# A change to a kernel

A Trainium2 kernel in Tile. Each change is traced through the code before it is run; then its result is given, and at the end why.

## The inputs

From the reference program:

~~~python
D_MODEL = 1024
BATCH = 1
SEQ = 512
DEPTH = 1
D_RNN = D_MODEL
N_LRU_BLOCKS = 16
LRU_BLOCK = D_RNN // N_LRU_BLOCKS
CONV_WIDTH = 4
LRU_C = 8.0
N_HEADS = 16
HEAD_DIM = 64
N_KV_GROUPS = 4
HEADS_PER_GROUP = N_HEADS // N_KV_GROUPS
D_ATTN = N_HEADS * HEAD_DIM
D_KV = N_KV_GROUPS * HEAD_DIM
CMP_LEN = 32
CMP_STRIDE = 16
CMP_HIDDEN = 256
SEL_LEN = 64
SEL_TOPK = 16
WINDOW = 512
Q_BLOCK = 64
FORCE_SCORE = 1e4
R_SEL = SEL_LEN // CMP_STRIDE
R_CMP = CMP_LEN // CMP_STRIDE
ALIBI_MAX_BIAS = 8.0
D_FF = 2816
D_PLE = 256
NORM_EPS = 1e-6
_IN_SIZES = (D_RNN, D_RNN, D_ATTN, D_KV, D_KV, D_KV, D_KV, D_KV, D_KV, 3 * N_HEADS, D_MODEL, D_MODEL)
D_IN = sum(_IN_SIZES)
IN_SPLITS = tuple(int(c) for c in np.cumsum(_IN_SIZES)[:-1])
DEPTH_2 = 2
CTX_LEN = 256
GRID_W = 64
N_HEADS_2 = 8
N_KV_HEADS = 2
GQA = N_HEADS_2 // N_KV_HEADS
ATTN_WIDTH = N_HEADS_2 * HEAD_DIM
KV_WIDTH = N_KV_HEADS * HEAD_DIM
WINDOW_2 = 128
ATTN_BLOCK = 128
ATTN_SCALE = HEAD_DIM ** -0.5
CHUNK = 128
def setup_inputs(seed=0):
    out = dict(first_inputs(seed))
    for name, value in second_inputs(seed + 1).items():
        if name != "x":
            out[name + "_2"] = value
    return out
def setup_inputs(seed=0):
    import zlib
    import numpy as np
    out = dict(_drawn_inputs(seed))
    spreads = {}
    factors = {'lru_ba': 7.438,
     'lru_bx': 5.674,
     'cmp_pos_k': 26.358,
     'cmp_pos_v': 3.229,
     'ple_b_gate': 23.205,
     'attn_sink_2': 46.497,
     'gm_bs_2': 23.555,
     'b_rg_2': 5.25,
     'b_re_2': 15.719,
     'ctx_2': 3.009}
    for name, (base, spread) in spreads.items():
        noise = np.random.default_rng([zlib.crc32(name.encode()), seed]).standard_normal(out[name].shape)
        drawn = base * np.exp(spread * noise) if base else spread * noise
        out[name] = jnp.asarray(drawn.astype(out[name].dtype))
    for name, factor in factors.items():
        out[name] = (out[name] * factor).astype(out[name].dtype)
    return out
~~~

## The kernel

This version passes the check below. Parts that the changes do not touch are left out, as marked.

~~~python
import functools
import math
import types
from contextlib import ExitStack
from itertools import chain
import numpy as np
import concourse.bass as bass
import concourse.tile as tile
from concourse import mybir
from concourse.bass import ds
F32 = mybir.dt.float32
F32R = mybir.dt.float32r
# ... lines 13 to 16 left out
OP = mybir.AluOpType
AX = mybir.AxisListType
PSUM = bass.MemoryType.PSUM
S, D, T4 = 512, 1024, 4
# ... lines 21 to 28 left out
def constants():
# ... lines 30 to 44 left out
    cos, sin = np.cos(ang).astype(np.float32), np.sin(ang).astype(np.float32)
    c["cos"] = np.stack([cos, cos], -2).reshape(128, 4, 64)
    c["sin"] = np.stack([-sin, sin], -2).reshape(128, 4, 64)
    j = np.arange(384)[None, :]
    c["band"] = np.where((j >= p) & (j <= p + 256), 0.0, BIG).astype(np.float32)
# ... lines 50 to 61 left out
class Stream:
# ... lines 63 to 65 left out
    def raw(self, c):
        if c < len(self.aps) and c not in self.raws:
            self.raws[c] = self.k.wload(self.aps[c], 8, 256)
    def half(self, c, h):
        if c < self.nsplit and (c, h) not in self.done:
            k = self.k
            self.raw(c)
# ... lines 73 to 81 left out
    def take(self, c, h):
        c += self.base
        self.raw(c + 1)
# ... lines 85 to 88 left out
class Kern:
# ... lines 90 to 94 left out
    def nm(self, s):
        self.n += 1
        return f"{s}_{self.n}"
# ... lines 98 to 100 left out
    def rsqrt(self, pool, v, scale, eps):
        nc = self.nc
        n = v.shape[-1]
        w = pool.tile([128, n], F32, name=self.nm("rq"), tag="rq", bufs=2)
        nc.vector.tensor_scalar(w, v, scale, eps, op0=OP.mult, op1=OP.add)
        s = pool.tile([128, n], I32, name=self.nm("rs"), tag="rs", bufs=2)
        nc.vector.tensor_scalar(s, w.bitcast(I32), 1, None, op0=OP.logical_shift_right)
        y = pool.tile([128, n], F32, name=self.nm("ry"), tag="ry", bufs=4)
        nc.vector.tensor_scalar(y.bitcast(I32), s, -1.0, float(0x5F3759DF), op0=OP.mult, op1=OP.add)
        t = pool.tile([128, n], F32, name=self.nm("rt"), tag="rt", bufs=2)
        c = 1.0
        for _ in range(3):
            if n == 1:
                nc.vector.scalar_tensor_tensor(t, y, w, y, op0=OP.mult, op1=OP.mult)
            else:
                nc.vector.tensor_tensor(t, y, w, op=OP.mult)
                nc.vector.tensor_tensor(t, t, y, op=OP.mult)
            nc.vector.scalar_tensor_tensor(y, t, -3.0 * c * c, y, op0=OP.add, op1=OP.mult)
            c = -2.0 * c ** 3
        nc.vector.tensor_scalar(y, y, 1.0 / c, None, op0=OP.mult)
        return y
# ... lines 122 to 127 left out
    def split(self, hi, lo, src):
        self.nc.scalar.activation(hi, src, AF.Copy)
        self.nc.vector.tensor_tensor(lo, src, hi.bitcast(F32), op=OP.subtract)
    def wload(self, ap, kt, cols):
        raw = self.wraw.tile([128, kt, cols], F32, name=self.nm("wr"), tag="wr")
        d = self.nc.sync.dma_start(raw, ap.rearrange("(k p) c -> p k c", p=128))
# ... lines 134 to 136 left out
        return raw
    def wchunk(self, ap, kt, cols, pool=None, raw=None):
        raw = self.wload(ap, kt, cols) if raw is None else raw
# ... lines 140 to 142 left out
        for k in range(0, kt, step):
            hi = pool.tile([128, step, cols], F32R, name=self.nm("wh"), tag="wh")
            lo = pool.tile([128, step, cols], F32R, name=self.nm("wl"), tag="wl")
            self.split(hi, lo, raw[:, k:k + step, :])
            out += [(hi[:, q, :], lo[:, q, :]) for q in range(step)]
        return out
    def run(self):
        nc, tc, a = self.nc, self.tc, self.a
        with ExitStack() as st:
# ... lines 152 to 155 left out
            self.small = st.enter_context(tc.tile_pool(name="small", bufs=2))
# ... lines 157 to 160 left out
            self.dram = st.enter_context(tc.tile_pool(name="dram", bufs=1, space=bass.MemoryType.DRAM))
            self.modd = [self.dram.tile([2, 6 * D], F32, name=f"modd{l}") for l in range(2)]
            self.first_block()
            self.second_block()
    def open_split(self):
        self.wsps = ExitStack()
        self.wsp = self.wsps.enter_context(self.tc.tile_pool(name="wsp", bufs=3, side="right"))
    def open_psum(self):
        self.pps = ExitStack()
        self.pp = self.pps.enter_context(self.tc.tile_pool(name="pp", bufs=3, space=PSUM))
# ... lines 171 to 181 left out
        r.src, r.dst, r.p2, r.p = {64: v[0], 32: v[2]}, {64: v[1], 32: v[3]}, v[4], v[5]
# ... lines 183 to 188 left out
    def open_work(self):
        tc = self.tc
        w = self.wst = ExitStack()
        self.wraw = w.enter_context(tc.tile_pool(name="wraw", bufs=2))
        self.wsp = w.enter_context(tc.tile_pool(name="wsp", bufs=3))
        self.open_psum()
    VECS2 = [("c_2", 8), ("c_ctx_2", 8), ("conv_w_2", 12), ("gm_bs_2", 8), ("ln2_g_2", 8), ("ln2_b_2", 8),
# ... lines 196 to 198 left out
    def vectors(self, z, engine):
        nc, a = self.nc, self.a
        for vecs in ((self.VECS, self.VECS2)[z],):
# ... lines 202 to 204 left out
            for name, n in vecs:
                src = a[name]
                src = bass.AP(tensor=src.tensor, offset=src.offset, ap=[[128, n], [1, 128]])
# ... lines 208 to 213 left out
    def norm_hT(self, pool, x, gain, hi, lo, work):
        nc = self.nc
        ss = self.small.tile([128, 4], F32, name=self.nm("ss"), tag="ss")
# ... lines 217 to 221 left out
        r = self.rsqrt(self.small, ss, 1.0 / D, 1e-6)
        for i, t in enumerate(xn):
            nc.vector.tensor_scalar(t, x[:, i, :], r[:, i:i + 1], None, op0=OP.mult)
        for j in range(8):
# ... lines 226 to 229 left out
            nc.vector.scalar_tensor_tensor(lo[:, j, :], pt, gain[:, j:j + 1], hi[:, j, :].bitcast(F32),
                                           op0=OP.mult, op1=OP.subtract)
    def first_block(self):
        nc, tc, a = self.nc, self.tc, self.a
        with ExitStack() as st:
# ... lines 235 to 239 left out
            xb = self.st.enter_context(tc.tile_pool(name="xb", bufs=1, side="right"))
# ... lines 241 to 243 left out
        self.rt = self.st.enter_context(tc.tile_pool(name="rt", bufs=1, side="right"))
        self.route_constants(self.rt)
        self.wraw = self.st.enter_context(tc.tile_pool(name="wraw", bufs=2, side="right"))
# ... lines 247 to 251 left out
    def proj(self, w, N=512):
        hh, hl = self.hT
        ps = [self.pp.tile([128, N], F32, name=self.nm("pj"), tag="pp") for _ in range(w[0][0].shape[-1] // 128)]
        for k0 in range(0, 8, 4):
            for m, p_ in enumerate(ps):
# ... lines 257 to 261 left out
    def projg(self, W, c, N):
        hh, hl = self.hT
        ps = [self.pp.tile([128, N], F32, name=self.nm("pj"), tag="pp") for _ in range(2)]
        for h in range(2):
            w = W.take(c, h)
# ... lines 267 to 273 left out
    def fill(self):
        if self.bg is not None:
            next(self.bg, None)
# ... lines 277 to 284 left out
    def mixer(self):
        nc, tc, a = self.nc, self.tc, self.a
        with ExitStack() as st:
            hp = st.enter_context(tc.tile_pool(name="hp", bufs=1))
            hh = hp.tile([128, 8, 512], F32R, name="hh")
            hl = hp.tile([128, 8, 512], F32R, name="hl")
            with tc.tile_pool(name="xp", bufs=1) as xp:
# ... lines 292 to 311 left out
            gwp = gws.enter_context(tc.tile_pool(name="gwp", bufs=1, side="right"))
            for br in ("sl", "w"):
                n = 304 if br == "sl" else 256
                if n > 256:
                    raw = gwp.tile([128, 8, n], F32, name="vgw")
                    for o, c in (("v" + br, slice(0, 256)), ("g", slice(256, n))):
                        src = a["w_in"][:, OFF[o]:OFF[o] + c.stop - c.start]
                        nc.sync.dma_start(raw[:, :, c], src.rearrange("(k p) c -> p k c", p=128))
                    hi = gwp.tile([128, 8, n], F32R, name="vgh")
                    lo = gwp.tile([128, 8, n], F32R, name="vgl")
                    for k in range(0, 8, 4):
                        self.split(hi[:, k:k + 4], lo[:, k:k + 4], raw[:, k:k + 4])
# ... lines 324 to 337 left out
            wk = self.wk = st.enter_context(tc.tile_pool(name="awork", bufs=2))
# ... lines 339 to 342 left out
            for c in range(4):
# ... lines 344 to 347 left out
                for m, ps in enumerate(self.proj(w)):
                    Q = []
                    for s in range(2):
# ... lines 351 to 353 left out
                        nc.vector.scalar_tensor_tensor(q[64:128], src, 0.125, q[0:64].bitcast(F32),
                                                       op0=OP.mult, op1=OP.subtract)
# ... lines 356 to 358 left out
    def keys(self, m):
        nc = self.nc
        KD = {}
        for br in ("sl", "w"):
            (ps,) = self.proj(self.win("k" + br, 128 * m, 128))
            for s in range(2):
# ... lines 365 to 370 left out
                nc.vector.tensor_tensor(kl[0:64], src, own, op=OP.subtract)
                nc.vector.tensor_tensor(kl[64:128], src, own, op=OP.subtract)
                KD[br, 2 * m + s] = (kh, kl)
        return KD
    def compress(self, kp):
# ... lines 376 to 378 left out
        with tc.tile_pool(name="cmp", bufs=1) as cp, tc.tile_pool(name="cpp", bufs=2, space=PSUM) as cpp:
            w1, w2, E = {}, {}, {}
            for kv in ("k", "v"):
# ... lines 382 to 390 left out
                for m, ps in enumerate(self.proj(w)):
# ... lines 392 to 399 left out
            G = {}
            for kv in ("k", "v"):
                ps = cpp.tile([128, 256], F32, name="hp" + kv, tag="hp")
# ... lines 403 to 408 left out
                G[kv] = xs
            for kv in ("k", "v"):
                ps = cpp.tile([128, 2, 128], F32, name="ht" + kv, tag="hp")
                for t in range(2):
                    nc.tensor.transpose(ps[:, t, :], G[kv][:, t * 128:(t + 1) * 128], self.ident)
                hid = cp.tile([128, 2, 128], F32, name="hid" + kv)
                nc.vector.tensor_copy(hid, ps)
                if kv == "k":
                    ps = cpp.tile([64, 128], F32, name="kcp", tag="hp")
# ... lines 418 to 423 left out
                    for s in range(2):
                        nc.vector.scalar_tensor_tensor(kl[s * 64:(s + 1) * 64], ps, 0.5, kh[0:64].bitcast(F32),
                                                       op0=OP.mult, op1=OP.subtract)
                else:
                    ps = cpp.tile([64, 4, 64], F32, name="vcp", tag="hp")
# ... lines 429 to 445 left out
    def pair(self, t, Q, KD):
# ... lines 447 to 464 left out
        nc.vector.tensor_tensor(pc, pc, m8[:, :, :, None].to_broadcast([128, 2, 4, 32]), op=OP.subtract)
# ... lines 466 to 484 left out
        for bi, br in enumerate(("sl", "w")):
            kh, kl = KD[br, g]
            PT = []
            for s in range(2):
                h = 2 * t + s
                B = wk.tile([128, 512], F32, name=self.nm("B"), tag="B")
                nc.gpsimd.tensor_scalar(B, dm, SLOPE[h], None, op0=OP.mult)
                pt_ = wk.tile([128, 4, 512], F32, name=self.nm("PT"), tag="PT", bufs=2)
                for i in range(4):
# ... lines 494 to 501 left out
                    nc.vector.tensor_tensor_reduce(P[:, :n], sc[:, :n], B[:, 384 - 128 * i:512], -1.0, 3.0e38,
# ... lines 503 to 526 left out
    def rnn_vectors(self):
# ... lines 528 to 545 left out
        for _ in range(4):
# ... lines 547 to 567 left out
    def rnn(self, c, yA):
# ... lines 569 to 571 left out
        H, X, G = [], [], []
# ... lines 573 to 585 left out
        for m in range(2):
# ... lines 587 to 589 left out
            G.append(g)
        for m in range(2):
# ... lines 592 to 612 left out
            nc.vector.tensor_mul(h, h, G[m])
# ... lines 614 to 627 left out
    def row(self, pool, name, ap, n=D, engine=None):
        t = pool.tile([128, n], F32, name=self.nm(name), tag=name)
        (engine or self.nc.scalar).dma_start(t, bass.AP(tensor=ap.tensor, offset=ap.offset, ap=[[0, 128], [1, n]]))
        return t
    def mix_out(self, xb):
# ... lines 633 to 637 left out
        with tc.tile_pool(name="wo", bufs=8) as wo, tc.tile_pool(name="mo", bufs=2) as mo, \
                tc.tile_pool(name="po", bufs=2, space=PSUM) as po:
# ... lines 640 to 648 left out
    def norm_add(self, x, o, g, pool):
        nc = self.nc
        t = pool.tile([128, 1024], F32, name=self.nm("nt"), tag="nt")
        ss = self.small.tile([128, 1], F32, name=self.nm("ss"), tag="ss1", bufs=4)
        nc.scalar.activation(t, o, AF.Square, accum_out=ss)
        r = self.rsqrt(self.small, ss, 1.0 / D, 1e-6)
        nc.vector.scalar_tensor_tensor(t, o, r, g, op0=OP.mult, op1=OP.mult)
        nc.vector.tensor_tensor(x, x, t, op=OP.add)
    def ffn(self):
# ... lines 658 to 663 left out
        with ExitStack() as st:
# ... lines 665 to 667 left out
            with ExitStack() as s2:
                hp = s2.enter_context(tc.tile_pool(name="hp2", bufs=1))
                hh = hp.tile([128, 8, 512], F32R, name="h2h")
                hl = hp.tile([128, 8, 512], F32R, name="h2l")
                self.hT = (hh, hl)
                with tc.tile_pool(name="fx", bufs=1) as fx:
                    self.norm_hT(None, x, self.v["norm_ffn_pre"], hh, hl, fx)
                fw = s2.enter_context(tc.tile_pool(name="fw", bufs=2))
                with tc.tile_pool(name="fp", bufs=4, space=PSUM) as fp:
                    keep, self.pp = self.pp, fp
                    self.bg = self.modulation(fw, fp, keep)
                    for c in range(NF // 2):
                        pg = self.proj(self.wchunk(chunk(2 * c), 8, 256, raw=raws.get(2 * c)))
                        T = []
# ... lines 682 to 686 left out
                        pu = self.proj(self.wchunk(chunk(2 * c + 1), 8, 256, raw=raws.get(2 * c + 1)))
# ... lines 688 to 690 left out
                    for _ in self.bg:
# ... lines 692 to 696 left out
            plw = self.pls.enter_context(tc.tile_pool(name="plw", bufs=4, side="right"))
# ... lines 698 to 702 left out
            with tc.tile_pool(name="o2", bufs=1) as o2p, tc.tile_pool(name="mo2", bufs=2) as mo, \
                    tc.tile_pool(name="dp", bufs=4, space=PSUM) as dp:
# ... lines 705 to 710 left out
                def add(i, ps):
                    sm = self.small.tile([128, 1], F32, name=self.nm("ss"), tag="ss1", bufs=4)
                    nc.vector.tensor_tensor(sm, ss[:, i, 0:1], ss[:, i, 1:2], op=OP.add)
                    r = self.rsqrt(self.small, sm, 1.0 / D, 1e-6)
                    for n, o in enumerate((o2[:, i], ps)):
# ... lines 716 to 720 left out
                for n in range(2):
                    po = [dp.tile([128, 512], F32, name=self.nm("dn"), tag="dn") for _ in range(4)]
# ... lines 723 to 736 left out
    def ple(self):
        nc, tc, a = self.nc, self.tc, self.a
        x = self.x
        with self.pls, tc.tile_pool(name="plep", bufs=1) as pl, tc.tile_pool(name="plw1", bufs=4) as plw1, \
                tc.tile_pool(name="plg", bufs=4, space=PSUM) as pg:
# ... lines 742 to 746 left out
            H = []
# ... lines 748 to 751 left out
            def turn(i):
                hi, lo = H[i]
                for h in range(2):
# ... lines 755 to 759 left out
                    nc.vector.tensor_tensor(lo[:, ks], ps, hi[:, ks].bitcast(F32), op=OP.subtract)
# ... lines 761 to 776 left out
            T = []
# ... lines 778 to 792 left out
    def modulation(self, pool, pp, pt_pool):
# ... lines 794 to 797 left out
        for r, n in enumerate(("c_2", "c_ctx_2")):
# ... lines 799 to 822 left out
        for l in range(2):
            for s in range(3):
# ... lines 825 to 827 left out
                for j in range(4):
                    o = ba.offset + s * 2048 + j * 512
                    nc.gpsimd.dma_start(modr[32 * j:32 * j + 2], bass.AP(tensor=ba.tensor, offset=o, ap=[[0, 2], [1, 512]]))
# ... lines 831 to 850 left out
    def mrow(self, pool, l, r, n, tag, engine=None):
        return self.row(pool, tag, self.modd[l][r, n * D:(n + 1) * D], D, engine)
    def second_block(self):
# ... lines 854 to 856 left out
        self.ctxd = self.dram.tile([256, D], F32, name="ctxd")
        self.W = None
        for l in range(2):
            self.layer(l)
    def transposeN(self, src, n, j, tag="pp"):
# ... lines 862 to 865 left out
    def affine_split(self, hi, lo, src, sc, sh, pool):
        nc = self.nc
        t = pool.tile([128, src.shape[-1]], F32, name=self.nm("af"), tag="af", bufs=2)
        nc.scalar.activation(t, src, AF.Identity, scale=sc, bias=sh)
        self.split(hi, lo, t)
    def layer(self, l):
        nc, tc, a = self.nc, self.tc, self.a
        NT = 4 if l else 6
        self.hxd = self.dram.tile([NT * 128, D], F32, name=f"hxd{l}")
        self.yd = self.dram.tile([NT * 256, D], F32, name=f"yd{l}")
        if l:
            self.open_split()
            self.open_psum()
        self.lrs = ExitStack()
        with ExitStack() as st:
            self.kvs = ExitStack()
            kv = self.kvs.enter_context(tc.tile_pool(name="kv", bufs=1, side="right"))
            self.open_route(l, NT, self.lrs.enter_context(tc.tile_pool(name="lr", bufs=1)), kv)
            nk = 768
# ... lines 885 to 913 stand in the diff
            else:
                self.project(c)
                c.hs.close()
                cw = c.st.enter_context(tc.tile_pool(name="cw", bufs=1, side="right"))
                c.wg = cw.tile([128, 8, 36], F32, name="wg1"), cw.tile([128, 2, 36], F32, name="c121")
                self.logit_parts(l, 1, *c.wg)
            self.logit_parts(l, 0, *self.wg)
            self.lws.close()
            if l == 0:
                x = self.open_side(l, 0)
                steps = self.side_input(x)
                with tc.tile_pool(name="po2", bufs=4, space=PSUM) as po:
                    self.side_out(c, po, steps)
            for _ in steps:
                pass
            c.st.close()
            sums.close()
            self.project(x)
            x.hs.close()
            self.W.raw(self.W.base + 1)
            self.kvs.close()
            self.wsps.close()
            with tc.tile_pool(name="po2", bufs=4, space=PSUM) as po:
# ... lines 937 to 939 left out
        with tc.tile_pool(name="ep", bufs=1, side="right") as ep:
            with tc.tile_pool(name="es", bufs=1) as es, tc.tile_pool(name="e2", bufs=1, side="right") as e2:
                self.expert_store(l, es, ep, e2)
                self.route(l, NT, es)
                self.experts(l, NT, ep)
            if l == 1:
                with tc.tile_pool(name="fin", bufs=2) as fin:
                    self.finish(fin)
        self.r0s.close()
        self.lrs.close()
        self.prev = self.yd
    def open_route(self, l, NT, pool, kv):
        T = lambda n, *sh, dt=F32: pool.tile([128, *sh], dt, name=f"{n}{l}")
        self.rd = types.SimpleNamespace(dm=T("rdm", NT, 4), ohg=T("rohg", NT, 4), dg=T("rdg", NT, 4), M=T("rM", NT, 32, dt=BF),
                                        OH=[T(f"rOH{k}", NT, 32, dt=BF) for k in range(2)])
        self.lbias = T("lbias", 36)
        for n, c0, c1 in (("b_rg_2", 0, 4), ("b_re_2", 4, 36)):
            src = self.a[n][l]
            self.nc.scalar.dma_start(self.lbias[:, c0:c1], bass.AP(tensor=src.tensor, offset=src.offset, ap=[[0, 128], [1, c1 - c0]]))
        self.wg = T("wg", 8, 36), T("c12", 2, 36)
# ... lines 960 to 966 stand in the diff
        gb, s2 = T("gb", 8, 2), T("s2", 8)
        vec = lambda n: self.v[n][:, 8 * l:8 * l + 8]
        nc.vector.tensor_scalar(s2, self.mcol(l, r, 4), 1.0, None, op0=OP.add)
        for z, n in enumerate(("ln1_g_2", "ln1_b_2")):
            nc.vector.tensor_tensor(gb[:, :, z], vec(n), s2, op=OP.mult)
        nc.vector.tensor_tensor(gb[:, :, 1], gb[:, :, 1], self.mcol(l, r, 3), op=OP.add)
        nc.vector.tensor_tensor(wg, wr, gb[:, :, 0:1].to_broadcast([128, 8, 36]), op=OP.mult)
        ps = self.pp.tile([2, 36], F32, name=self.nm("c12p"), tag="pp")
        for k in range(8):
            nc.tensor.matmul(ps, gb[:, k, :], wr[:, k, :], start=k == 0, stop=k == 7)
        rows = T("c12r", 36)[0:2]
        nc.vector.tensor_copy(rows, ps)
        ps = self.pp.tile([128, 2, 36], F32, name=self.nm("c12p"), tag="pp")
        for z in range(2):
# ... lines 981 to 989 stand in the diff
        c.N = c.NT * 128
        c.place = "right" if r else "left"
        c.st, c.hs = ExitStack(), ExitStack()
        mp = c.st.enter_context(tc.tile_pool(name="mixp", bufs=1, side=c.place))
        if not c.kv_only:
            c.mix = mp.tile([128, 8, c.N], F32R, name="mh"), mp.tile([128, 8, c.N], F32R, name="ml")
        c.x = self.x
        if r:
            c.x = mp.tile([128, 2, 1024], F32, name="cx")
            if l == 0:
                nc.scalar.dma_start(c.x, a["ctx_2"][0].rearrange("(i p) d -> p i d", p=128))
        return c
    def side_input(self, c):
        nc, tc, a = self.nc, self.tc, self.a
        l, r, NT, N, x = c.l, c.r, c.NT, c.N, c.x
        hp = c.hs.enter_context(tc.tile_pool(name="hp2_", bufs=1, side=c.place))
        hh = hp.tile([128, 8, N], F32R, name="lh")
        hl = hp.tile([128, 8, N], F32R, name="ll")
        c.hT = hh, hl
# ... lines 1009 to 1015 stand in the diff
            nc.vector.tensor_tensor(sc1, self.v["ln2_g_2"], sc1, op=OP.mult)
            sh1 = sh_
        with ExitStack() as st:
            afp = st.enter_context(tc.tile_pool(name="afp", bufs=2, side=c.place))
            n = 2 if l else NT
            for i in range(0, NT, n):
                if l:
# ... lines 1023 to 1029 stand in the diff
                    src = self.transposeN(x[:, i:i + n, :], n, j)
# ... lines 1031 to 1045 stand in the diff
    def tokpairs(self, W, c, NT):
        w = W.both(c)
        for i2 in range(NT // 2):
            ps = self.pp.tile([128, 2, 256], F32, name=self.nm("tk"), tag="pp")
            for i1 in range(2):
                self.projtok(ps[:, i1, :], w, 2 * i2 + i1)
            for i1 in range(2):
                yield 2 * i2 + i1, ps[:, i1, :]
    def rope(self, out, src, i, nh, wk):
        nc = self.nc
        t = wk.tile([128, nh * 64], F32, name=self.nm("rp"), tag="g2", bufs=1)
        c = self.cos[:, i, None, :].to_broadcast([128, nh, 64])
        nc.vector.tensor_tensor(out.rearrange("p (h d) -> p h d", d=64), src.rearrange("p (h d) -> p h d", d=64), c, op=OP.mult)
        sv = src.rearrange("p (h b e d) -> p h b e d", b=2, e=2, d=16)
        tv = t.rearrange("p (h b e d) -> p h b e d", b=2, e=2, d=16)
        sn = self.sin[:, i].rearrange("p (b e d) -> p b e d", b=2, e=2)
        for e in range(2):
            nc.vector.tensor_tensor(tv[:, :, :, e], sv[:, :, :, 1 - e],
                                    sn[:, None, :, e].to_broadcast([128, nh, 2, 16]), op=OP.mult)
        nc.vector.tensor_tensor(out, out, t, op=OP.add)
    def project(self, c):
        nc, tc, a, v = self.nc, self.tc, self.a, self.v
# ... lines 1068 to 1075 stand in the diff
        pend = []
        def put(post):
            if len(pend) == 2:
                pend.pop(0)()
            pend.append(post)
        def turned(src, n):
            pt = self.pp.tile([128, n, 128], F32, name=self.nm("tq"), tag="pp")
            for q in range(n):
                nc.tensor.transpose(pt[:, q, :], src[:, q * 128:(q + 1) * 128], self.ident)
            return pt
        def key(i, ps):
            kt = wk.tile([128, 128], F32, name=self.nm("kt"), tag="g1", bufs=4)
            if r == 0:
                self.rope(kt, ps[:, 0:128], i, 2, wk)
            else:
                nc.vector.tensor_copy(kt, ps[:, 0:128])
            nc.scalar.activation(self.V2[:, k0 + i, :], ps[:, 128:256], AF.Copy)
            def post():
                pt = turned(kt, 1)[:, 0, :]
                cs = slice((k0 + i) * 128, (k0 + i + 1) * 128)
                for g in range(2):
# ... lines 1097 to 1101 left out
                    nc.vector.tensor_tensor(kl[0:64, cs], src, own, op=OP.subtract)
                    nc.vector.tensor_tensor(kl[64:128, cs], src, own, op=OP.subtract)
            return post
        def query(i, ps, QS):
# ... lines 1106 to 1110 left out
            def post():
                pt = turned(qt, 2)
                for s in range(2):
# ... lines 1114 to 1116 left out
                    nc.vector.scalar_tensor_tensor(QS[s][64:128, :, i * 128:(i + 1) * 128], src, 0.125,
                                                   hi.bitcast(F32), op0=OP.mult, op1=OP.subtract)
            return post
        for i, ps in self.tokpairs(W, 0, NT):
            put(key(i, ps))
        Q = []
        if not c.kv_only:
            for q in range(2):
                Q.append([hp.tile([128, 2, N], F32R, name=self.nm("Q"), tag=f"Q{s}{q}") for s in range(2)])
                for i, ps in self.tokpairs(W, 1 + q, NT):
                    put(query(i, ps, Q[q]))
            self.bg = chain(self.gm_mix(l, NT, c.mix, hp, wk, W, 3), self.conv_mix(l, NT, c.mix, wk, W, 5))
# ... lines 1129 to 1131 left out
        if not c.kv_only:
            with tc.tile_pool(name="sp2", bufs=2, space=PSUM) as sp, tc.tile_pool(name="op2", bufs=1, space=PSUM) as op_:
                self.attention(Q, NT, r, c.mix, wk, sp, op_)
            for _ in self.bg:
                pass
            self.bg = None
            W.base += 8
# ... lines 1139 to 1185 left out
    def scores(self, h, n, q, NT, r, wk, sp):
# ... lines 1187 to 1191 left out
        nm_ = self.nsink[:, h:h + 1]
        n4 = wk.tile([128, 4], F32, name=self.nm("n4"), tag="n4", bufs=4)
        n1, n2, z, zs = (n4[:, i:i + 1] for i in range(4))
        if nl:
            sc = sp.tile([128, nl], F32, name=self.nm("s2"), tag="sps")
            for i_, kk in enumerate((kh, kl)):
                nc.tensor.matmul(sc, q, kk[:, lo * 128:lo * 128 + nl], start=i_ == 0, stop=i_ == 1)
            b0 = (lo - n + 1) * 128
            nc.vector.tensor_tensor_reduce(P[:, :nl], sc, self.band[:, b0:b0 + nl], -1.0, nm_, OP.add, OP.min, n1)
            nm_ = n1
        sc = sp.tile([128, 256], F32, name=self.nm("s2"), tag="sps")
        for i_, kk in enumerate((kh, kl)):
# ... lines 1204 to 1206 left out
        nc.scalar.activation(zs, self.sink[:, h:h + 1], AF.Exp, bias=n2)
# ... lines 1208 to 1211 left out
    def conv_mix(self, l, NT, mix, wk, W, c0):
# ... lines 1213 to 1215 left out
        for m, ps in enumerate((yield from self.projg(W, c0, N))):
# ... lines 1217 to 1221 left out
        for m, ps in enumerate((yield from self.projg(W, c0 + 1, N))):
# ... lines 1223 to 1229 left out
        for m, ps in enumerate((yield from self.projg(W, c0 + 2, N))):
            nc.vector.tensor_tensor(Y[m], Y[m], ps, op=OP.mult)
            self.split(mix[0][:, 4 + m, :], mix[1][:, 4 + m, :], Y[m])
    def gm_mix(self, l, NT, mix, hp, wk, W, c0):
# ... lines 1234 to 1241 left out
        u = hp.tile([128, NT, 256], F32, name="gmu")
        for i, ps in self.tokpairs(W, c0, NT):
# ... lines 1244 to 1248 left out
        for i, ps in self.tokpairs(W, c0 + 1, NT):
# ... lines 1250 to 1253 left out
            mv = wk.tile([128, 2], F32, name=self.nm("mv"), tag="bmv", bufs=2)
            nc.vector.bn_stats(st, t)
            nc.vector.bn_aggr(mv, st)
            rs = self.rsqrt(self.small, mv[:, 1:2], 1.0, 4e-6)
            nc.vector.tensor_scalar(t, t, mv[:, 0:1], rs, op0=OP.subtract, op1=OP.mult)
            ps = self.pp.tile([128, 256], F32, name=self.nm("gs"), tag="pp")
            for g in range(4):
                nc.tensor.matmul(ps[:, g * 64:(g + 1) * 64], wT[:, g, :], t[:, g * 64:(g + 1) * 64], start=True, stop=True)
            for g in range(4):
                gs = slice(g * 64, (g + 1) * 64)
                nc.vector.scalar_tensor_tensor(u[:, i, gs], ps[:, gs], bs[:, g:g + 1], u[:, i, gs], op0=OP.add, op1=OP.mult)
            yield
        for q in range(2):
            ps = self.transposeN(u, NT, q)
            nc.scalar.activation(mix[0][:, 6 + q, :], ps, AF.Copy, scale=0.5)
            nc.vector.scalar_tensor_tensor(mix[1][:, 6 + q, :], ps, 0.5, mix[0][:, 6 + q, :].bitcast(F32),
                                           op0=OP.mult, op1=OP.subtract)
    def layer_norm(self, x, src, pool):
        nc = self.nc
        st = pool.tile([128, 2, 6], F32, name=self.nm("lst"), tag="lst", bufs=2)
        for h in range(2):
# ... lines 1275 to 1280 stand in the diff
        nc.vector.bn_aggr(mv, st)
        rs = self.rsqrt(self.small, mv[:, 1:2], 1.0, 1e-6)
        nb = pool.tile([128, 1], F32, name=self.nm("lnb"), tag="lnb", bufs=2)
        nc.vector.scalar_tensor_tensor(nb, mv[:, 0:1], -1.0, rs, op0=OP.mult, op1=OP.mult)
        return rs, nb
    def side_out(self, c, po, steps=None):
        nc, tc, a = self.nc, self.tc, self.a
        l, r, NT, x, mix = c.l, c.r, c.NT, c.x, c.mix
        i0 = 4 if r else 0
        st = c.st
        if r == 0:
            self.open_front(l)
            w = []
            for q in range(4):
                self.W.raw(self.W.base + q)
                raw = self.W.raws.pop(self.W.base + q)
                t = self.place16(f"wo{q}", 2, 8, 256, dt=F32R)
                for k in range(0, 8, 4):
                    self.split(t[:, 0, k:k + 4], t[:, 1, k:k + 4], raw[:, k:k + 4])
                w.append([(t[:, 0, k], t[:, 1, k]) for k in range(8)])
            self.W = None
        rw = st.enter_context(tc.tile_pool(name="rows", bufs=1, side=c.place))
        so = st.enter_context(tc.tile_pool(name="so", bufs=2, side=c.place))
        nst = 2 if r else 4
        def row(n):
            src = a[n][l]
            if r:
                return self.row(rw, n, src, D, nc.sync)
            t = so.tile([128, 1024], F32, name=n, tag="st", bufs=nst)
            nc.sync.dma_start(t, bass.AP(tensor=src.tensor, offset=src.offset, ap=[[0, 128], [1, D]]))
# ... lines 1311 to 1313 left out
        B = row("ln1_b_2")
        C2 = self.mrow(rw, l, r, 3, "C2r", nc.sync)
        G = row("ln1_g_2")
        t = so.tile([128, 1024], F32, name="c2t", tag="st", bufs=nst) if r else B
        nc.gpsimd.tensor_scalar(A2, A2, 1.0, None, op0=OP.add)
        nc.gpsimd.tensor_tensor(t, A2, B, op=OP.mult)
        nc.gpsimd.tensor_tensor(C2, C2, t, op=OP.add)
        nc.gpsimd.tensor_tensor(A2, A2, G, op=OP.mult)
# ... lines 1322 to 1327 left out
        def begin():
            t = so.tile([128, 1024], F32, name=self.nm("st"), tag="st", bufs=nst)
            return t, so.tile([128, 2, 6], F32, name=self.nm("lst"), tag="lst", bufs=NT)
        def half(i, h, o, tile):
            t, st = tile
            hs = slice(h * 512, (h + 1) * 512)
            nc.vector.tensor_tensor(t[:, hs], o, g1[:, hs], op=OP.mult)
            nc.vector.scalar_tensor_tensor(t[:, hs], x[:, i, hs], ALPHA, t[:, hs], op0=OP.mult, op1=OP.add)
            nc.vector.bn_stats(st[:, h], t[:, hs])
        def inputs(i, t, sc):
# ... lines 1338 to 1344 left out
            if r:
                nc.gpsimd.tensor_tensor(x[:, i, :], x[:, i, :], G, op=OP.mult)
                nc.gpsimd.tensor_tensor(x[:, i, :], x[:, i, :], B, op=OP.add)
# ... lines 1348 to 1362 left out
        def part(i, h, t, sc):
            halves = logits(t, h, wg)
            next(halves)
# ... lines 1366 to 1381 left out
        def follow():
            late[:] = [z for z in late if next(z, self) is None]
            for z in new:
                next(z)
            late.extend(new)
            new.clear()
            if steps:
                next(steps, None)
# ... lines 1390 to 1392 left out
        for q, i in units:
# ... lines 1394 to 1397 left out
            prod(O[i], i, q, self.W.both(q) if r else w[q])
# ... lines 1399 to 1410 left out
            new.append(part(i, h, tiles[i][0], sc))
# ... lines 1412 to 1415 left out
        if r:
            self.W.base += 4
    def pick(self, i0, i1, le, pool):
# ... lines 1419 to 1421 left out
        T = lambda name, *sh: pool.tile([128, n, *sh], F32, name=self.nm(name), tag=name, bufs=1)
# ... lines 1423 to 1433 left out
        for k in range(2):
# ... lines 1435 to 1438 left out
            nc.vector.tensor_tensor(dd, v, b8(m[k]), op=OP.subtract)
            if k == 0:
                nc.vector.tensor_tensor(dg, g, b4(gm), op=OP.subtract)
# ... lines 1442 to 1458 left out
        nc.vector.tensor_tensor(d.dm[:, ti], m[1], m[0], op=OP.subtract)
    def route(self, l, NT, ep):
# ... lines 1461 to 1473 left out
        with ExitStack() as st:
            wk = st.enter_context(tc.tile_pool(name="rk", bufs=1))
            rp = st.enter_context(tc.tile_pool(name="rps", bufs=1, space=PSUM))
            T = lambda n, *sh, dt=F32, p=128: wk.tile([p, *sh], dt, name=n)
# ... lines 1478 to 1600 left out
    def open_front(self, l):
        self.r0s = ExitStack()
        self.rp = self.r0s.enter_context(self.tc.tile_pool(name="r0", bufs=1, side="right"))
        self.R13 = [[self.rp.tile([128, 4, 2, 512], F32, name=f"r130{i}") for i in range(2)]]
        self.r16 = self.r0s.enter_context(self.tc.tile_pool(name="r16", bufs=4, side="right"))
        self.g2 = [self.rp.tile([128, D * BLOCK[l] // 128], F32, name=f"g2s{r}") for r in range(2 - l)]
    def load_front(self, l):
        nc, g2 = self.nc, self.g2
        self.R2 = [[self.wraw.tile([128, 2, 1024], F32, name=f"r20{i}", tag="wr") for i in range(2)]]
# ... lines 1610 to 1612 left out
        CX = D // ng
        for r, t in enumerate(g2):
            for z in range(ng):
                src = self.modd[l][r, 5 * D + z * CX:5 * D + (z + 1) * CX]
                nc.sync.dma_start(t[z * BLOCK[l]:(z + 1) * BLOCK[l]], bass.AP(tensor=src.tensor, offset=src.offset, ap=[[0, BLOCK[l]], [1, CX]]))
        if l == 0:
            nc.gpsimd.tensor_tensor(g2[1], g2[1], g2[0], op=OP.subtract)
# ... lines 1620 to 1633 left out
    def expert_store(self, l, es, ep, e2):
# ... lines 1635 to 1640 left out
        self.xg = [ep.tile([128, D // ng], F32, name=f"xg{i}") for i in range(2 * ng)]
# ... lines 1642 to 1649 left out
        src = src.rearrange("o p f -> p (o f)")
# ... lines 1651 to 1656 left out
    def experts(self, l, NT, ep):
# ... lines 1658 to 1664 left out
        with ExitStack() as st:
# ... lines 1666 to 1668 left out
            py = st.enter_context(tc.tile_pool(name="py", bufs=2, space=PSUM))
# ... lines 1670 to 1672 left out
            yd = self.yd.rearrange("t (h c) -> (t h) c", h=ng)
            def gather(i, tokc):
                pin(nc.gpsimd.indirect_dma_start(xg[i % XG], None, hx, bass.IndirectOffsetOnAxis(tokc.bitcast(U32), 0),
# ... lines 1676 to 1685 left out
            def first(H, X, s, n):
# ... lines 1687 to 1707 left out
            def scatter(Y, dstc, gate, isc):
# ... lines 1709 to 1714 left out
                d = nc.gpsimd.indirect_dma_start(yd, bass.IndirectOffsetOnAxis(dstc.bitcast(U32), 0), ys, None,
                                                 bounds_check=NT * 256 * ng - 1, oob_is_err=False)
                for e in out:
                    tc.declare_no_dep(d.ins, e.ins, reason="rows of other slots")
# ... lines 1719 to 1728 left out
            def place(i):
                return 0 if i % 2 == 0 else 1 + i // 2 % 2
            def ld(i, n):
# ... lines 1732 to 1737 left out
                self.expert_load(l, place(i), n, e, new > 0)
# ... lines 1739 to 1742 left out
            rows = [(n, i) for n, i in (("ln1_g_2", l), ("ln1_b_2", l), ("ln2_g_2", 1), ("ln2_b_2", 1))][:2 + 2 * l]
            self.rows = [self.row(ep, n, a[n][i], D, nc.sync) for n, i in rows]
            for i, n in ((0, 0), (0, 1), (0, 2), (0, 3), (1, 0), (1, 1), (1, 2), (1, 3), (3, 0), (3, 1), (3, 2), (3, 3)):
                ld(i, n)
            X = {0: turn(xg[0], nx, "xT")}
            H, Y, A = {}, {}, {}
            for i, n in order:
# ... lines 1750 to 1755 left out
                if n < 2:
                    first(H[i], X[i], place(i), n)
                else:
                    second(Y[i], A[i], place(i), n - 2)
# ... lines 1760 to 1774 left out
            if l == 0:
                self.W = self.stream(1)
                self.W.raw(0)
                self.W.raw(1)
            more = nc.values_load(self.cnt[:, 0:1], min_val=0, max_val=self.NI - NS)
            with tc.For_i(0, more, 1) as iv:
                ev = ep.tile([1, 1], I32, name="ev")
                nc.vector.tensor_copy(ev, self.eid[:, ds(iv + NS, 1)])
                tk = ep.tile([128, 2], I32, name="tk")
                nc.vector.tensor_copy(tk[:, 0:1], self.tok[:, ds(iv + NS, 1)])
                nc.vector.tensor_copy(tk[:, 1:2], self.dst[:, ds(iv + NS, 1)])
                tg = ep.tile([128, 2], F32, name="tg")
                nc.vector.tensor_copy(tg[:, 0:1], self.gate[:, ds(iv + NS, 1)])
                if l == 0:
                    nc.vector.tensor_copy(tg[:, 1:2], self.isc[:, ds(iv + NS, 1)])
                e = nc.sync.value_load(ev, min_val=0, max_val=31)
                gather(0, tk[:, 0:1])
                for n in range(4):
                    self.expert_load(l, 0, n, ds(e, 1))
                xx = turn(xg[0], nx, "xT")
                hh = bank(ph, "ph")
                for n in range(2):
                    first(hh, xx, 0, n)
                aa = turn(silu(hh), na, "aT")
                yy = bank(py, "py")
                for n in range(2):
                    second(yy, aa, 0, n)
# ... lines 1802 to 1809 stand in the diff
                hs = slice(h * 512, (h + 1) * 512)
                for k, (w, t) in enumerate(((self.aident, x), (self.ident, y[:, 0]), (self.ident, y[:, 1]))):
                    nc.tensor.matmul(ps[:, hs], w, t[:, hs], start=k == 0, stop=k == 2)
            return ps
        t = y[:, 0, :]
        (nc.gpsimd if by == "POOL" else nc.vector).tensor_tensor(t, t, y[:, 1, :], op=OP.add)
        nc.vector.scalar_tensor_tensor(t, x, ALPHA, t, op0=OP.mult, op1=OP.add)
        return t
    def open_sums(self, st, pool):
        self.aident = pool.tile([128, 128], F32, name=self.nm("aid"), tag="aid", bufs=1)
        self.nc.vector.tensor_scalar(self.aident, self.ident, ALPHA, None, op0=OP.mult)
        return st.enter_context(self.tc.tile_pool(name="fsp", bufs=2, space=PSUM))
    def moe_norm(self, x, i, pool, pp, by):
# ... lines 1823 to 1829 stand in the diff
            for i, by in enumerate(("DVE", "PE", "POOL", "PE")):
                x = self.x[:, i, :]
                out = a["out"][i * 128:(i + 1) * 128, :]
                if i < 3:
                    self.moe_norm(x, i, pool, pp, by)
                    (nc.vector if i else nc.gpsimd).tensor_tensor(x, x, G, op=OP.mult)
                    nc.gpsimd.tensor_tensor(x, x, B, op=OP.add)
                    nc.sync.dma_start(out, x)
                    continue
                t = self.moe_sum(x, i, pool, pp, by)
                st6 = pool.tile([128, 2, 6], F32, name=self.nm("lst"), tag="lst", bufs=2)
                for h in range(2):
                    nc.vector.bn_stats(st6[:, h], t[:, h * 512:(h + 1) * 512])
                mv = pool.tile([128, 2], F32, name=self.nm("lmv"), tag="lmv", bufs=2)
                nc.vector.bn_aggr(mv, st6)
                rs = self.rsqrt(self.small, mv[:, 1:2], 1.0, 1e-6)
                for h in range(2):
                    hs = slice(h * 512, (h + 1) * 512)
                    nc.vector.scalar_tensor_tensor(x[:, hs], t[:, hs], mv[:, 0:1], G[:, hs], op0=OP.subtract, op1=OP.mult)
                    nc.vector.scalar_tensor_tensor(x[:, hs], x[:, hs], rs, B[:, hs], op0=OP.mult, op1=OP.add)
                    (nc.scalar if h else nc.sync).dma_start(out[:, hs], x[:, hs])
# ... lines 1851 to 1854 left out
def kernel(**inputs):
# ... lines 1856 to 1871 left out
    a["out"] = nc.dram_tensor("out", (S, D), F32, kind="ExternalOutput").ap()
# ... lines 1873 to 1877 left out
    return np.asarray(res.results[0]["out"]).reshape(1, S, D)
~~~

## The check

Each version is built for the chip and then run in the instruction-level simulator with its race detector on. The run must end, and the outputs must be finite and agree with the reference within bounds. A version can fail by a data race, a semaphore race, a deadlock, NaN or inf, wrong values, a read of memory that it has not written, or a refusal by the build. The simulator fills memory that was never written with NaN and refuses most reads of bytes that still belong to an earlier tile. Tile gives a tile its slot at its first write; tiles of one tag take their slots in the order in which the code first writes them, while other ready work may be reordered; a deadlock over slots is found when the kernel is built.

## Change 1, to the kernel above

~~~diff
--- before.py
+++ after.py
@@ -885,29 +885,47 @@
             self.K2 = [(kv.tile([128, nk], F32R, name=f"k2h{g}"), kv.tile([128, nk], F32R, name=f"k2l{g}")) for g in range(2)]
             self.V2 = kv.tile([128, 6, 128], F32, name="v2")
             self.sink = kv.tile([128, 8], F32, name="sink")
-            sk = a["attn_sink_2"][l]
-            nc.scalar.dma_start(self.sink, bass.AP(tensor=sk.tensor, offset=sk.offset, ap=[[0, 128], [1, 8]]))
             self.nsink = kv.tile([128, 8], F32, name="nsink")
-            nc.vector.tensor_scalar(self.nsink, self.sink, -1.0, None, op0=OP.mult)
             self.band = kv.tile([128, 384], F32, name="band")
-            nc.scalar.dma_start(self.band, a["c_band"])
             self.cos = kv.tile([128, 4, 64], F32, name="cos")
-            nc.scalar.dma_start(self.cos, a["c_cos"])
             self.sin = kv.tile([128, 4, 64], F32, name="sin")
-            nc.scalar.dma_start(self.sin, a["c_sin"])
+            def tables(queue):
+                sk = a["attn_sink_2"][l]
+                self.router_weights(l, self.wr0, queue)
+                for t, n in ((self.cos, "c_cos"), (self.sin, "c_sin"), (self.band, "c_band")):
+                    queue.dma_start(t, a[n])
+                queue.dma_start(self.sink, bass.AP(tensor=sk.tensor, offset=sk.offset, ap=[[0, 128], [1, 8]]))
+                nc.vector.tensor_scalar(self.nsink, self.sink, -1.0, None, op0=OP.mult)
+            if l == 0:
+                tables(nc.scalar)
             self.zero = kv.tile([128, 1], F32, name="zero")
             nc.gpsimd.memset(self.zero, 0.0)
             sums = ExitStack()
             if l:
                 self.fyp = sums.enter_context(tc.tile_pool(name="fyp", bufs=2, side="right"))
+                self.gb = self.fyp.tile([128, 2, 1024], F32, name="gb", tag="gb", bufs=1)
+                self.fyb = 3
                 self.fsp = self.open_sums(sums, self.fyp)
             c = self.open_side(l, 1)
-            for _ in self.side_input(c):
+            steps = self.side_input(c)
+            if l:
+                next(steps)
+                with tc.issue_after(self.part):
+                    self.W = self.stream(l)
+                    self.W.raw(0)
+            for _ in steps:
                 pass
             if l:
                 x = self.open_side(l, 0)
                 steps = self.side_input(x)
-                next(steps)
+                first = self.part
+                with tc.issue_after(first):
+                    next(steps)
+                    self.W.raw(1)
+                    for z, n in enumerate(("ln2_g_2", "ln2_b_2")):
+                        src = a[n][0]
+                        nc.sync.dma_start(self.gb[:, z], bass.AP(tensor=src.tensor, offset=src.offset, ap=[[0, 128], [1, D]]))
+                    tables(nc.sync)
                 self.project(c)
                 c.hs.close()
                 c.wg = None
@@ -960,7 +978,6 @@
         self.lws = ExitStack()
         self.lwp = kv if l else self.lws.enter_context(self.tc.tile_pool(name="lw", bufs=1))
         self.wr0 = self.lwp.tile([128, 8, 36], F32, name="wr0")
-        self.router_weights(l, self.wr0)
     def logit_parts(self, l, r, wg, c12):
         nc, wr = self.nc, self.wr0
         T = lambda n, *sh: self.lwp.tile([128, *sh], F32, name=self.nm(n))
@@ -981,9 +998,9 @@
             nc.tensor.matmul(ps[:, z], self.ident[0:2, z:z + 1].to_broadcast([2, 128]), rows, start=True, stop=True)
         nc.vector.tensor_copy(c12[:, 0], ps[:, 0])
         nc.vector.tensor_tensor(c12[:, 1], ps[:, 1], self.lbias, op=OP.add)
-    def router_weights(self, l, wr):
+    def router_weights(self, l, wr, queue):
         for n, c0, c1 in (("w_rg_2", 0, 4), ("w_re_2", 4, 36)):
-            self.nc.scalar.dma_start(wr[:, :, c0:c1], self.a[n][l].rearrange("(k p) c -> p k c", p=128))
+            queue.dma_start(wr[:, :, c0:c1], self.a[n][l].rearrange("(k p) c -> p k c", p=128))
     def open_side(self, l, r):
         nc, tc, a = self.nc, self.tc, self.a
         c = types.SimpleNamespace(l=l, r=r, NT=2 if r else 4, kv_only=l == 1 and r == 1)
@@ -1009,7 +1026,7 @@
         sc1 = hp.tile([128, 8], F32, name="sc1")
         nc.vector.tensor_scalar(sc1, self.mcol(l, r, 1), 1.0, None, op0=OP.add)
         sh1 = self.mcol(l, r, 0)
-        if l:
+        if l and r:
             sh_ = hp.tile([128, 8], F32, name="sh1")
             nc.vector.tensor_tensor(sh_, self.v["ln2_b_2"], sc1, op=OP.mult)
             nc.vector.tensor_tensor(sh_, sh_, sh1, op=OP.add)
@@ -1023,7 +1040,11 @@
                     for q in range(i, i + n):
                         if r:
                             nc.sync.dma_start(x[:, q, :], self.ctxd[q * 128:(q + 1) * 128, :])
-                        self.moe_norm(x[:, q, :], q + 4 * r, self.fyp, self.fsp, ("PE", "DVE", "PE", "POOL")[q] if r == 0 else ("POOL", "PE")[q])
+                        if r:
+                            self.moe_norm(x[:, q, :], q + 4, self.fyp, self.fsp, ("DVE", "PE")[q])
+                        else:
+                            t = self.moe_sum(x[:, q, :], q, self.fyp, self.fsp, ("PE", "DVE", "PE", "PE")[q])
+                            self.gained_norm(x[:, q, :], t, self.gb, self.fyp)
                     yield
                 ts = slice(i * 128, (i + n) * 128)
                 for j in range(8):
@@ -1031,15 +1052,6 @@
                     self.affine_split(hh[:, j, ts], hl[:, j, ts], src, sc1[:, j:j + 1], sh1[:, j:j + 1], afp)
                     if l == 0:
                         yield
-            if l and r == 0:
-                gb = self.fyp.tile([128, 2, 1024], F32, name="gb", tag="fy", bufs=4)
-                for z, n in enumerate(("ln2_g_2", "ln2_b_2")):
-                    src = a[n][0]
-                    nc.scalar.dma_start(gb[:, z], bass.AP(tensor=src.tensor, offset=src.offset, ap=[[0, 128], [1, D]]))
-                G, B = gb[:, 0], gb[:, 1]
-                for q in range(NT):
-                    nc.gpsimd.tensor_tensor(x[:, q, :], x[:, q, :], G, op=OP.mult)
-                    nc.gpsimd.tensor_tensor(x[:, q, :], x[:, q, :], B, op=OP.add)
     def stream(self, l):
         cols = lambda w, os: [self.a[w][l, :, o * 256:(o + 1) * 256] for o in os]
         return Stream(self, (cols("w_in_2", (2, 0, 1, 6, 7, 4, 5, 3)) + cols("w_out_2", range(4))) * (2 - l), 4)
@@ -1068,8 +1080,8 @@
         l, r, NT, N = c.l, c.r, c.NT, c.N
         self.hT = c.hT
         k0 = 0 if r == 0 else 4
+        hp = c.hs.enter_context(tc.tile_pool(name="h2", bufs=1, side=c.place))
         wk = c.hs.enter_context(tc.tile_pool(name="l2w", bufs=2, side=c.place))
-        hp = c.hs.enter_context(tc.tile_pool(name="h2", bufs=1, side=c.place))
         if self.W is None:
             self.W = self.stream(l)
         W = self.W
@@ -1275,6 +1287,16 @@
             nc.vector.bn_stats(st[:, h], src[:, h * 512:(h + 1) * 512])
         rs, nb = self.ln_scale(st, pool)
         nc.scalar.activation(x, src, AF.Identity, scale=rs, bias=nb)
+    def gained_norm(self, x, src, gb, pool):
+        nc = self.nc
+        st = pool.tile([128, 2, 6], F32, name=self.nm("lst"), tag="lst", bufs=2)
+        for h in range(2):
+            nc.vector.bn_stats(st[:, h], src[:, h * 512:(h + 1) * 512])
+        mv = pool.tile([128, 2], F32, name=self.nm("lmv"), tag="lmv", bufs=2)
+        nc.vector.bn_aggr(mv, st)
+        rs = self.rsqrt(self.small, mv[:, 1:2], 1.0, 1e-6)
+        nc.vector.scalar_tensor_tensor(x, src, mv[:, 0:1], gb[:, 0], op0=OP.subtract, op1=OP.mult)
+        nc.vector.scalar_tensor_tensor(x, x, rs, gb[:, 1], op0=OP.mult, op1=OP.add)
     def ln_scale(self, st, pool):
         nc = self.nc
         mv = pool.tile([128, 2], F32, name=self.nm("lmv"), tag="lmv", bufs=2)
@@ -1802,8 +1824,8 @@
                 scatter(yy, tk[:, 1:2], tg[:, 0:1], tg[:, 1:2])
     def moe_sum(self, x, i, pool, pp, by):
         nc = self.nc
-        y = pool.tile([128, 2, 1024], F32, name=self.nm("fy"), tag="fy", bufs=4)
-        nc.sync.dma_start(y, self.prev[i * 256:(i + 1) * 256, :].rearrange("(p k) d -> p k d", k=2))
+        y = pool.tile([128, 2, 1024], F32, name=self.nm("fy"), tag="fy", bufs=self.fyb)
+        self.part = nc.sync.dma_start(y, self.prev[i * 256:(i + 1) * 256, :].rearrange("(p k) d -> p k d", k=2)).ins
         if by == "PE":
             ps = pp.tile([128, 1024], F32, name=self.nm("fs"), tag="fs")
             for h in range(2):
@@ -1823,7 +1845,7 @@
         self.layer_norm(x, self.moe_sum(x, i, pool, pp, by), pool)
     def finish(self, pool):
         nc, a = self.nc, self.a
-        self.prev = self.yd
+        self.prev, self.fyb = self.yd, 4
         G, B = self.rows[2:]
         with ExitStack() as st:
             pp = self.open_sums(st, pool)
~~~

### Trace

1. The diff, hunk by hunk.
   - `layer`: the loads of `sink`, `band`, `cos`, `sin` and `wr0`, and the `nsink` compute, move into `tables(queue)`. It is called at once for `l == 0` and later on `nc.sync` for `l == 1`. `self.gb` [128, 2, 1024] (tag "gb", bufs=1) and `self.fyb = 3` are new. A fresh `Stream`, `raw(0)`, `raw(1)`, two `gb` DMAs and `issue_after` blocks are new.
   - `open_route` and `router_weights`: the load leaves `open_route`, and a queue argument appears.
   - `side_input`: the folded gain and bias now apply only for `l and r`. The r == 0 side calls `moe_sum` and then `gained_norm` with `self.gb`. The gpsimd gain block with its local `gb` goes.
   - `project`: pools "h2" and "l2w" swap order.
   - `gained_norm` is new. `moe_sum` takes `bufs=self.fyb` and records `self.part`. `finish` sets `fyb` to 4.

2. `tables` for l = 0. Does any reader come before it? `wr0` is created in `open_route`, which runs before the `kv` tiles, and `tables(nc.scalar)` runs before `side_input`. `nsink` is computed after the `sink` DMA inside the same function, and Tile makes the semaphore. The readers `logit_parts`, `rope` and `scores` are all called later. Closed for l = 0.

3. `tables` for l = 1. The call follows `next(steps)` and precedes `self.project(c)`. For c (r = 1) `key` takes the `tensor_copy` branch, so `cos` is not needed there, and `project(x)` comes later still. `self.logit_parts(l, 0, *self.wg)` is after `project(c)`, so `wr0` is written. The queue changes from scalar to sync, and both may issue DMAs. Closed.

4. The new stream. `experts` at l = 0 already ran `self.W = self.stream(1)` with `raw(0)` and `raw(1)`, so layer 1 now makes another `Stream` and the older pair is never read. Can the two "wr" slots block? The older tiles' visible accessor is their load; a release depends on a tile's accessors, so each frees its slot when that DMA completes. New `raw(0)` then `raw(1)` take two slots, and `project(c)` consumes chunk 0 through `W.both(0)`. The printed lines show a repeated load but no cycle. Lines 134 to 136 of `wload` are left out.

5. `issue_after(self.part)`. `self.part` is the `.ins` of a sync DMA. It is set inside `moe_sum`, which the first `next(steps)` of c runs for q = 0 and 1 before its `yield`. So it exists when first used, and the edges point from later instructions to an earlier one. No cycle arises. `first` holds c's q = 1 load and is older than everything in the second block.

6. Space and operands. `fyp` held four "fy" tiles of 2 x 1024 x 4 = 8192 bytes, 32768 in all; now three plus one `gb` of 8192 also make 32768. In `gained_norm`, `src` may be the PSUM tile from the "PE" branch, with `gb` in SBUF. The Trainium skill's PSUM page allows a Vector instruction one PSUM tensor input, so that is legal. `rs` and `mv[:, 0:1]` are [128, 1] scalars. `fsp` has two 4 KiB buffers, four banks, as before.

7. `gb` writers and readers. Who writes `self.gb` before its first read? The tile is made in `layer` by `self.fyp.tile(...)`, which writes nothing. Its printed writes are the two lines `nc.sync.dma_start(self.gb[:, z], ...)`. They stand after `next(steps)` and `self.W.raw(1)` in the second `issue_after` block.

8. What `next(steps)` traces for x: `l = 1`, `r = 0`, `NT = 4`, `n = 2`. Is there a `yield` ahead of the first norm? From `side_input`'s head to the loop the printed lines hold only tile creations, the `sc1` and `sh1` computes and the pools "hp2_" and "afp", with no `yield`. At i = 0, `for q in range(0, 2)` runs.
   - q = 0: `moe_sum` with "PE", then `self.gained_norm(x[:, 0, :], t, self.gb, self.fyp)`. This emits `scalar_tensor_tensor(x, src, mv[:, 0:1], gb[:, 0], ...)` and `scalar_tensor_tensor(x, x, rs, gb[:, 1], ...)`.
   - q = 1: `moe_sum` with "DVE", then the same two reads.
   - Only then does `yield` return to `layer`, which traces the `gb` DMAs.
   So four Vector reads of `gb` precede its first write in program order.

9. Can anything turn that order round? Tile takes dependencies from the access history in traced order, so a later write is a write-after-read against those reads, never their producer. `issue_after(first)` only adds edges on the sync queue behind c's load, and orders nothing between the `gb` DMA and the Vector engine. The local `gb` in `logit_parts` and the removed `gb` are different tiles. At q = 2 and 3 the reads come after the DMAs and are right, but q = 0 and 1 are not. No schedule that respects the recorded order supplies the gain and bias to those two blocks.

10. `sc1` and `sh1` for x. With `if l and r`, x uses plain `sc1` and `sh1` on rows that already carry gain and bias, and c keeps the folded form. The algebra is consistent, and the removed gpsimd block would otherwise have applied the gain twice. Closed.

11. The pool swap in `project`. Both pools sit on the same `c.hs` stack and close together, so last-in first-out still holds. `finish` sets `fyb` to 4 before `moe_sum`. Closed.

12. Weighing. The repeated stream costs only traffic, and the moved tables are written before use. The first reads of `self.gb` at layer 1, blocks q = 0 and 1, have no write before them on any schedule. The expected failure is a read of a tile that has not been written.

Verdict before the run: it reads memory that it has not written, or goes out of bounds (chance of passing: 3 in 100).

### Result

The version read memory that it had not written, or went out of bounds.

~~~text
RuntimeError: Attempt to read data for sbuf tensor gb_16906 (id: 2027) accessed memory that's potentially conflicting with
  - r132_2365_13368 (line 1643, 
~~~

## Trying a fix

Step 8 found this fault. The tensor gb_16906 (id 2027) in the message is `self.gb`, read at q = 0 and 1 before any write. The second number, r132_2365_13368 (line 1643), belongs to the earlier tile on those bytes; the message is cut there.

~~~diff
--- before.py
+++ after.py
@@ -921,9 +921,9 @@
                 first = self.part
                 with tc.issue_after(first):
-                    next(steps)
-                    self.W.raw(1)
                     for z, n in enumerate(("ln2_g_2", "ln2_b_2")):
                         src = a[n][0]
                         nc.sync.dma_start(self.gb[:, z], bass.AP(tensor=src.tensor, offset=src.offset, ap=[[0, 128], [1, D]]))
+                    next(steps)
+                    self.W.raw(1)
                     tables(nc.sync)
                 self.project(c)
~~~

Both halves of `self.gb` are now written before the four Vector reads at q = 0 and 1, so Tile records a true read-after-write and waits. The queue edge behind `first` stays, and the space total is unchanged. The loads wait for the earlier tile on their bytes, whose uses are all older. The remaining risk is a second fault that the first hid, such as the repeated `Stream` or the left-out lines of `wload`; neither shows a cycle in print. Chance of passing: 84 in 100.

The patched version passed the check.

The run confirms the order: with both halves of `self.gb` traced before `next(steps)`, the reads wait for them and the check passes (not run on a chip). The patch cures the fault and adds no surplus edge. It gives up only the place of these loads behind the r == 0 side's first two "fy" loads and `raw(1)`. By the traced order the loop could also stand right after `self.gb` is made; no run tried that place. No run tested the other hunks alone. What the text before the patch calls the second number in the message, r132_2365_13368, is a tensor's name.

## Why change 1 failed

The rule comes from the language and the check: dependencies follow traced order, and a tile gets its slot at its first write, so a read traced before every write waits for no load. Before the change, the local `gb` was loaded directly ahead of the gpsimd block that read it.

A chip would be harmed too (not run): nothing in the recorded order makes these Vector reads wait for the gain and bias, so the first two blocks could be normalised with whatever those SBUF bytes held.

The trace in hindsight. The forecast before the first run was right. Step 8 decided it, by following `side_input` to its first `yield`; step 9 showed that nothing reverses the order.

Recounted: three 8192-byte "fy" tiles plus one 8192-byte `gb` make 32768 bytes, as four did before; q = 0 and 1 with two reads each make four. Step 7 miscounts in one place: it speaks of "the two lines" that write `gb`, but there is one line, which the loop runs twice; nothing rests on that count.

Step 4 noted that part of `wload` is left out and rested its no-cycle finding on the printed lines. The patched version keeps the second `Stream`, `issue_after` and the moved `tables`, and its pass settles those doubts for the check.

To carry over. When a change loads a shared tile beside a generator that reads it, run the generator by hand, `yield` by `yield`, up to the first read and check that the load is traced before the `next` that reaches the first read.
